# A change to a kernel

A Trainium2 kernel in raw Bass. Each change is traced through the code before it is run; then its result is given, and at the end why.

## The inputs

From the reference program:

~~~python
D_MODEL = 1024
BATCH = 1
SEQ = 256
DEPTH = 2
PLE_DIM = 256
DIFF_HEADS = 8
DIFF_HEAD_DIM = 64
DIFF_V_DIM = 2 * DIFF_HEAD_DIM
MLA_HEADS = 8
MLA_Q_RANK = 384
MLA_KV_RANK = 256
MLA_NOPE_DIM = 64
MLA_ROPE_DIM = 32
MLA_V_DIM = 64
ROPE_THETA = 10000.0
REL_BUCKETS = 32
REL_MAX_DIST = 128
DENSE_FF = 2816
N_EXPERTS = 8
TOP_K = 2
EXPERT_FF = 3584
EXPERT_BLOCK = 128
Q_BLOCK = 128
EPS = 1e-5
DEEPNORM_ALPHA = (2.0 * DEPTH) ** 0.25
DEEPNORM_BETA = (8.0 * DEPTH) ** -0.25
N_DENSE = (DEPTH + 1) // 2
N_MOE = DEPTH // 2
DIFF_Q_COLS = DIFF_HEADS * 2 * DIFF_HEAD_DIM
DIFF_K_COLS = DIFF_HEADS * 2 * DIFF_HEAD_DIM
DIFF_V_COLS = DIFF_HEADS * DIFF_V_DIM
GATE_COLS = 2 * D_MODEL
IN_SIZES = (DIFF_Q_COLS, DIFF_K_COLS, DIFF_V_COLS, MLA_Q_RANK, MLA_KV_RANK, MLA_ROPE_DIM, GATE_COLS)
IN_SPLIT_IDX = [sum(IN_SIZES[:j + 1]) for j in range(len(IN_SIZES) - 1)]
IN_COLS = sum(IN_SIZES)
D_FF = 2816
A_CHUNK = 128
A_GROUPS = 4
A_GROUP_DIM = 128
B_WINDOW = 128
C_HEADS = 4
def setup_inputs(seed=0):
    out = dict(first_inputs(seed))
    for name, value in second_inputs(seed + 1).items():
        if name != "x":
            out[name + "_2"] = value
    return out
def setup_inputs(seed=0):
    import zlib
    import numpy as np
    out = dict(_drawn_inputs(seed))
    spreads = {}
    factors = {'mla_kv_norm_g': 3.198, 'attn_sinks_2': 3.117, 'b_gate': 4.577}
    for name, (base, spread) in spreads.items():
        noise = np.random.default_rng([zlib.crc32(name.encode()), seed]).standard_normal(out[name].shape)
        drawn = base * np.exp(spread * noise) if base else spread * noise
        out[name] = __import__('jax').numpy.asarray(drawn.astype(out[name].dtype))
    for name, factor in factors.items():
        out[name] = (out[name] * factor).astype(out[name].dtype)
    return out
~~~

## The kernel

This version passes the check below. Parts that the changes do not touch are left out, as marked.

~~~python
import math
from contextlib import ExitStack
import numpy as np
import concourse.bass as bass
from concourse import mybir
F32 = mybir.dt.float32
I32 = mybir.dt.int32
U32 = mybir.dt.uint32
ALU = mybir.AluOpType
ACT = mybir.ActivationFunctionType
AX = mybir.AxisListType.X
P = 128
SEQ = 256
HALVES = SEQ // P
D = 1024
KT = D // P
LAYERS = 2
ALPHA = (2.0 * LAYERS) ** 0.25
LN_EPS, RMS_EPS = 1e-5, 1e-6
HEADS = 8
DENSE_FF, EXPERT_FF, EXPERTS = 2816, 3584, 8
Q_RANK, KV_RANK, ROPE, NOPE, MLA_V = 384, 256, 32, 64, 64
HALF_ROPE = ROPE // 2
MLA_QK = NOPE + ROPE
LATENT = Q_RANK + KV_RANK + ROPE
BUCKETS, MAX_DIST = 32, 128
MAPS1 = HEADS + HEADS // 2
MAPS2 = HEADS // 2
PAIRS1 = HEADS // 2
BIAS_JOBS = 4
BLOCK_ROWS = P // BUCKETS
GROUPS1 = P // BLOCK_ROWS
LAM_INIT = [0.8 - 0.6 * math.exp(-0.3 * i) for i in range(LAYERS)]
MAGIC = 1.5 * 2.0 ** 23
TWO_PI = (6.28125, 0.0019350051879882812, 3.019916050561733e-07)
PI_DOWN = 3.1415925
D_FF = 2816
A_GROUPS = 4
C_HEADS, C_V = 4, 256
SWA_DIM = 64
FF_STEP = 256
UNIT = 3 * KT * FF_STEP
UP = 2 * KT * FF_STEP
GEMM = KT * 512
SLOTS = 4
FFN_STEPS = DENSE_FF // FF_STEP
DOWN_UNITS = (FFN_STEPS + 1) // 2
FOLDS_AHEAD = 2 * 7
FFN_UNITS = FFN_STEPS + DOWN_UNITS
EXPERT_UNIT = 3 * KT * P
EXPERT_UP = 2 * KT * P
# ... lines 52 to 57 stand in the diff
BLOCK2 = MOE_START
LAYER2 = 2 * FFN_UNITS + MIX2
FFN2_START = BLOCK2 + FFN_UNITS + MIX2
DENSE = 0
assert DENSE_FF == D_FF and LAYER2 % SLOTS == 0 and EXPERT_UNITS % ROUND == 0 and ROUND * EXPERT_UNIT <= SLOTS * UNIT
MAP = P + 2 * P
NEG = -1e30
COLS1 = dict(b_gate=0, subln=16, q_norm=17, kv_norm=20)
COLS2 = dict(ffn1=0, mix=8, b_gate=16, v_norm=40, ret=44, ffn2=52)
N_COLS1, N_COLS2 = 22, 60
START_LOADS = 8
CAP = 5 * SEQ * 2 // EXPERTS // 4
GROUPS = 2
STRIP = P // GROUPS
def t5_thresholds():
    n = np.arange(0, 4 * MAX_DIST)
    exact = BUCKETS // 2
    ratio = np.maximum(n, 1).astype(np.float32) / np.float32(exact)
    large = exact + (np.log(ratio) / np.float32(math.log(MAX_DIST / exact)) * np.float32(BUCKETS - exact)).astype(np.int32)
    bucket = np.where(n < exact, n, np.minimum(large, BUCKETS - 1))
    return [int(np.argmax(bucket >= b)) for b in range(1, BUCKETS)]
def order(*names):
    return {name: i for i, name in enumerate(names)}
def attention_order(maps, between, name):
    out = []
    for i in range(maps + 3):
        out += [f"{name}{n}" for n in between[i]]
        if i < maps:
            out.append(f"scores{i}")
        if 0 <= i - 2 < maps:
            out.append(f"turn{i - 2}")
        if 0 <= i - 3 < maps:
            out.append(f"values{i - 3}")
    return out
def spread(*counts):
    ends = np.cumsum(counts)
    return [range(end - count, end) for end, count in zip(ends, counts)]
C_GATES = spread(0, 0, 1, 0, 1, 0, 0)
SEVENS = order("a_u", "b_q", "c_q", "c_k", "c_v0", "c_v1", "c_g0", "c_g1", "gate_a0", "gate_a1", "gate_b0", "gate_b1", "gate_c0", "gate_c1",
               "branch_c0", "branch_c1")
def ended(*names):
    return [part for name in names for part in (name, f"{name}_end")]
GATES1 = spread(1, 1, 1, 1, 1, 1, 1, 1, 1, 2, 2, 2, 1, 0, 0)
QKV_SEVENS = order("dq0", "dq1", "dk0", "dk1", "dv0", "dv1")
def halves_of(*names):
    return [part for name in names for part in (name, f"{name}_end")]
JOBS1 = [order(
# ... lines 105 to 108 left out
    "ple_proj0", "ple_proj1", "x_turn1", *last) for with_bias, last in (
# ... lines 110 to 150 left out
        self.sem, self.per = sem, per
# ... lines 152 to 158 left out
def build(nc, a, out):
    with ExitStack() as ctx:
        def sb(name, words, dtype=F32):
            return ctx.enter_context(nc.sbuf_tensor(name, [P, words], dtype))
        ring = sb("weight_ring", SLOTS * UNIT)
# ... lines 164 to 171 left out
        routing = sb("routing", HALVES * EXPERTS * 8)
# ... lines 173 to 191 left out
        extra = [ring[:, n * UNIT + GEMM:(n + 1) * UNIT] for n in range(SLOTS)]
# ... lines 193 to 214 left out
        reached = [ring[:, n * UNIT + GEMM:n * UNIT + GEMM + 4 * MAP].rearrange("p (c k) -> p c k", c=4) for n in range(2)]
        bias_rows = [ring[:, n * UNIT + GEMM:n * UNIT + GEMM + 4 * MAP].rearrange("p (r k) -> p r k", r=4) for n in range(2, 4)]
# ... lines 217 to 226 left out
        gate1 = [ring[:, n * UNIT + GEMM:(n + 1) * UNIT].rearrange("p (k t) -> p k t", k=KT) for n in range(2)]
# ... lines 228 to 231 left out
        router = view(60, KT * EXPERTS + EXPERTS + 3 * P)
# ... lines 233 to 285 left out
        slot_of, pick = (view(24 + n * 2 * EXPERTS / 256, 2 * EXPERTS, "p (h e) -> p h e", h=HALVES) for n in range(2))
        mask = routing[:, 64:80].rearrange("p (h e) -> p h e", h=HALVES)
        mask2 = routing[:, 80:96].rearrange("p (h e) -> p h e", h=HALVES)
        top_gate = routing[:, 48:64].rearrange("p (h e) -> p h e", h=HALVES)
        def new(name):
            return ctx.enter_context(nc.semaphore(name))
        loaded = [new(f"slot{i}_loaded") for i in range(SLOTS)]
        unit_used = new("unit_used")
        start_loaded = new("start_loaded")
        x_loaded = [new(f"x_part{i}_loaded") for i in range(KT // 2)]
        once = Signals(new, "once_", consts=3, setup=19, lam_sum=1, lam_exp=1, trig=2, bias=HEADS, ind=2 + 2 * GROUPS1, bias_moved=2 * BIAS_JOBS * 16,
                       tables_loaded=16, sinks=LAYERS, tops=6, top_exp=1, pick=10, masked=5, slotted=2,
                       row_loaded=16, g=2, stored=32)
        def attention(jobs):
            return dict(biased=2 * jobs, maxed=2 * jobs, negated=jobs, exped=4 * jobs, inverse=jobs,
                        weighed=4 * jobs, turned=jobs, values=jobs)
        f = Signals(new, "first_", full=len(JOBS1[0]), eps_added=7, **attention(MAPS1), lam_weight=8,
                    latent=2, latent_sq=4, latent_rs=2, latent_n=4, cqT=3, ckvT=2, q_rows=2, kv_rows=4, rope_tmp=16,
                    kcat=4, q_rot=4, qT=2, kT=2, qkv_copied=6, o_sq=4, o_rs=1, o_n=2, oT=2,
                    bias_rows=BIAS_JOBS, gate=16, sigmoid=16, m_tmp=2, mT=4, mix=2, ln_stats=8, ln_aggr=4, ln_rs=4, ln_n=4, x=4,
                    norm_rows=32, turned_x=4, ple_loaded=32, ple_rows=2, ple_sig=2, embedded=4)
        s = Signals(new, "second_", full=len(JOBS2), eps_added=9, **attention(MAPS2), sink_diff=4, sink_exp=4, sink_added=4,
                    params=32, sq=6, rs=6, n=6, turned_act=24, turned_dve=24, av=1, av_sq=2, av_rs=1, av_n=2, ws=1, uT=1,
                    ya_tmp=4, yaT=1, bkv=3, bk_moved=32, cqw=1, ckw=1, cg=1, scT=4, state=1,
                    o_stats=8, o_aggr=8, o_rs=2, o_n=8, yc=2, ycT=8, gate=24, m_tmp=4, mT=6, mix=2,
                    mix_tokens=8, mix_weights=4 * len(SEVENS), first_copied=len(SEVENS), merged=7 * len(SEVENS))
        qkv = Signals(new, "qkv_", summed=4 + 4 * len(QKV_SEVENS), merged=7 * len(QKV_SEVENS))
        moe = Signals(new, "expert_", hidden=EXPERT_UNITS, silu=EXPERT_UNITS, gated=EXPERT_UNITS, taken=4)
        expert_loaded = [new(f"expert_unit{q}_loaded") for q in range(ROUND)]
        expert_used = new("expert_unit_used")
        route = Signals(new, "route_", hot=2, turned=1, gathered=1, columns=1, copied_act=2, copied_dve=3,
                        y_turned=2, scattered=2, cleared=1)
        ffn = Signals(new, "ffn_", hidden=1, silu=2 * FFN_STEPS + 1, gated=FFN_STEPS + 1, token_sum=4, weight_sum=4 * (FFN_STEPS - 1),
                      folded=7 * (FFN_STEPS - 1), down_sum=8 * FFN_STEPS, paired=FFN_STEPS - 4, summed=7, taken=11)
        def slot(c, k_tiles, width):
            base = (c % SLOTS) * UNIT
            return ring[:, base:base + k_tiles * width].rearrange("p (k n) -> p k n", k=k_tiles)
        def landed(c, turns):
            return loaded[c % SLOTS], 16 * (c // SLOTS + 1) + 16 * turns
        def up_weights(c):
            return slot(c, 2 * KT, FF_STEP).rearrange("p (m k) n -> p m k n", m=2)
        def down_weights(c0, p):
            base = (c0 + FFN_STEPS + p // 2) % SLOTS * UNIT + p % 2 * 2 * D
            return ring[:, base:base + 2 * D].rearrange("p (i n) -> p i n", i=2)
        def up_group(u, j, m):
            at = j * SEQ + m * P
            return psum[:, 4 * (1 - u % 2) + at // 512, at % 512:at % 512 + P]
        def up_groups(u, j):
            at = j * SEQ
# ... lines 335 to 343 stand in the diff
        def early_gate():
            return banks(JOBS1[1], "rank")[:, 1]
        def banks(jobs, name):
            b = 2 * FIXED_PAIR.get(name, jobs[name] % 4)
            return psum[:, b:b + 2]
        def merged(l, name):
            return s["merged"].by(l, 7 * SEVENS[name] + 7)
        def mix_weights(name, j):
            n = SEVENS[name]
            return extra[2 * (n % 2) + j // 2][:, j % 2 * GEMM // 4:(j % 2 + 1) * GEMM // 4]
        def mix_terms(name):
            if name in ("c_g0", "c_g1"):
                return cg_terms
            return early_terms if SEVENS[name] < SEVENS["gate_a0"] else late_terms
        def qkv_merged(name):
            return qkv["merged"].by(0, 7 * QKV_SEVENS[name] + 7)
        def qkv_weights(name, j):
            n = QKV_SEVENS[name]
            return extra[2 * (n % 2) + j // 2][:, j % 2 * GEMM // 4:(j % 2 + 1) * GEMM // 4]
        block = ctx.enter_context(nc.Block())
        @block.sync
        def _(sp):
            def load(c, turns, source, words=GEMM):
                if not (isinstance(turns, int) and c + SLOTS * turns < SLOTS):
                    sp.wait_ge(unit_used, c - SLOTS + 1 + SLOTS * turns)
                base = (c % SLOTS) * UNIT
                sp.dma_start(ring[:, base:base + words], source).then_inc(loaded[c % SLOTS], 16)
            def load_ffn(name, n, c0, turns):
                for u in range(FFN_STEPS):
                    load(c0 + u, turns, a[name + "_up"][(n * FFN_STEPS + u) * P:(n * FFN_STEPS + u + 1) * P, :])
                for d in range(DOWN_UNITS):
                    words = 2 * D * min(2, FFN_STEPS - 2 * d)
                    load(c0 + FFN_STEPS + d, turns, a[name + "_down"][(n * DOWN_UNITS + d) * P:(n * DOWN_UNITS + d + 1) * P, 0:words], words)
            for i in range(KT // 2):
                for place, name, words in ((arena, "xT", 2 * SEQ), (ring, "first_wide", 2 * 512)):
                    last = i == KT // 2 - 1 and name == "first_wide"
                    sp.dma_start(place[:, i * words:(i + 1) * words], a[name][0:P, i * words:(i + 1) * words]).then_inc(loaded[0] if last else x_loaded[i], 16)
            narrow = {1: ("latent1", KT * (LATENT - 512)), 8: ("w_uq", 3 * 768), 9: ("w_ukv", 2 * D), MIX1: ("ple_proj", 2 * D)}
            c = 0
            for l in range(LAYERS):
                wide = 0
                for u in range(MIX1 + PLE):
                    if c == 0:
                        wide += 1
                    elif u in narrow:
                        name, words = narrow[u]
                        load(c, 0, a[name][l * P:(l + 1) * P, :], words)
                    else:
                        at = l * 18 + (33 - wide if l == 1 and wide >= 16 else wide)
                        load(c, 0, a["first_wide"][at * P:(at + 1) * P, :])
                        wide += 1
                    c += 1
                    if c == 2:
                        sp.wait_ge(start_loaded, 16 * START_LOADS)
                    if c == SLOTS:
                        sp.dma_start(x_rows[:], a["x_rows"][:, :]).then_inc(start_loaded, 16)
# ... lines 400 to 412 stand in the diff
                with sp.Fori(0, ROUNDS) as g:
                    load_round(e, g)
            sp.wait_ge(expert_used, EXPERTS * EXPERT_UNITS)
            for l in range(LAYERS):
                turns = l * (LAYER2 // SLOTS)
                load_ffn("ffn1", l, BLOCK2, turns)
                for view_, name in ((wsT, "spatial_w"), (bs, "spatial_b")):
                    sp.dma_start(view_, a[name][bass.ds(l * P, P), :].rearrange("p (g t) -> p g t", g=A_GROUPS)).then_inc(s["params"].sem, 16)
                wide = 0
                for u in range(MIX2):
                    c = BLOCK2 + FFN_UNITS + u
                    if u == 3:
                        load(c, turns, a["swa_kv"][bass.ds(l * P, P), :], KT * 256)
                    else:
                        load(c, turns, a["second_wide"][bass.ds((l * (MIX2 - 1) + wide) * P, P), :])
                        wide += 1
                load_ffn("ffn2", l, FFN2_START, turns)
            sp.wait_ge(*s["mix"].by(LAYERS - 1))
            sp.dma_start(last_row, a["final_norm"][:, :]).then_inc(once["row_loaded"].sem, 16)
            for h in range(HALVES):
                sp.wait_ge(*once["g"].by(0, h + 1))
                sp.dma_start(out[h * P:(h + 1) * P, :], xn[:, h]).then_inc(once["stored"].sem, 16)
            sp.wait_ge(*once["stored"].by(0))
        @block.gpsimd
        def _(pool):
            def root(sig, l, name, added, o, mean, eps):
                at = 2 * HEADS * (1 if eps == LN_EPS else 2)
                nc.gpsimd.tensor_tensor(out=o, in0=mean, in1=consts[:, at:at + o.shape[1]], op=ALU.add).then_inc(sig["eps_added"].sem, 1)
                pool.wait_ge(*sig["eps_added"].by(l, added))
                nc.gpsimd.tensor_tensor(out=o, in0=o, in1=consts[:, 0:o.shape[1]], op=ALU.pow).then_inc(sig[name].sem, 1)
            def latent_roots(l):
                for n in range(2):
                    pool.wait_ge(*f["latent_sq"].by(l, 2 * n + 2))
                    root(f, l, "latent_rs", n + 1, rs[:, 2 * n:2 * n + 2], sq[:, 2 * n:2 * n + 2], LN_EPS)
            def half_root(l, n, h, added):
                pool.wait_ge(*s["sq"].by(l, 2 * n + h + 1))
                root(s, l, "rs", added, rs[:, h:h + 1], sq[:, h:h + 1], RMS_EPS)
            def layernorm_root(l, n, h):
                pool.wait_ge(*f["ln_aggr"].by(l, 2 * n + h + 1))
                root(f, l, "ln_rs", 4 + 2 * n + h, rs[:, h:h + 1], mean_var[:, h:h + 1, 1], LN_EPS)
            for n, value in enumerate((-0.5, LN_EPS, RMS_EPS)):
                nc.gpsimd.memset(consts[:, 2 * HEADS * n:2 * HEADS * (n + 1)], value).then_inc(once["consts"].sem, 1)
            pool.wait_ge(*once["consts"].by(0))
            for l in range(LAYERS):
                latent_roots(l)
                if l == 0:
                    pool.wait_ge(*once["bias"].by(0))
# ... lines 460 to 497 left out
        def _(pe):
            open_units = [0]
            def count_unit(m):
                if open_units[0]:
                    m.then_inc(unit_used, open_units[0])
# ... lines 503 to 522 left out
            def turn_rows(jobs, name, source, tiles, first):
                for n in range(tiles):
                    for h in range(HALVES):
                        m = pe.transpose(pair(jobs, name)[:, n * SEQ + h * P:n * SEQ + (h + 1) * P],
                                         source[:, h, first + n * P:first + (n + 1) * P], ident[:])
# ... lines 528 to 544 left out
            def network(which, c0, turns, begin=None, finish=None):
                def whole_unit():
# ... lines 547 to 549 left out
                    for h in range(1 if begin is None else HALVES):
# ... lines 551 to 553 left out
                        for i in range(2):
# ... lines 555 to 561 left out
                            if h == 1 or begin is None:
                                if i == 0:
                                    mm.then_inc(ffn["hidden"].sem, 1)
                                else:
                                    mm.then_inc(unit_used, 1)
                def up_unit(u, q, t):
# ... lines 568 to 587 left out
                    mm.then_inc(unit_used, 1)
                whole_unit()
                pe.wait_ge(*ffn["token_sum"].by(which))
                with pe.Fori(0, 2) as g:
                    for q in range(1, 1 + SLOTS):
                        up_unit(SLOTS * g + q, q, turns + g)
                for u in (FFN_STEPS - 2, FFN_STEPS - 1):
                    up_unit(u, u, turns)
                def down(p, name):
                    b, first, second = down_weights(c0, p), hidden[:, 2 * p], hidden[:, 2 * p + 1]
                    t, hs = down_sum[p % 4], hidden_sum[p % 4]
                    lo, hi = slice(0, 512), slice(512, D)
                    bank, lhs, rhs = dict(
                        P1=(2, first[:, 0:P], b[:, 0, lo]), P6=(3, hs[:, 1], t[:, 1]), P2=(0, second[:, 0:P], b[:, 1, lo]),
                        P7=(1, hs[:, 2], t[:, 2]), P5=(4, hs[:, 0], t[:, 0]), P3=(5, hs[:, 3], b[:, 1, hi]),
                        P4=(7, second[:, P:SEQ], t[:, 3]))[name]
                    return pe.matmul(psum[:, bank], lhs, rhs, start=p == 0, stop=p == FFN_STEPS - 1, skip_group_check=True)
                for p in range(FFN_STEPS - 4):
                    pe.wait_ge(*landed(c0 + FFN_STEPS + p // 2, turns))
                    pe.wait_ge(*ffn["down_sum"].by(which, 8 * p + 8))
                    for name in ("P1", "P6", "P2", "P7", "P5", "P3", "P4"):
                        if p == 0 and name == "P5":
                            pe.wait_ge(*ffn["folded"].by(which, FOLDS_AHEAD + 7 * (FFN_STEPS - 1)))
                        m = down(p, name)
                        if name == "P1":
                            count_unit(m)
                    m.then_inc(ffn["paired"].sem, 1)
                    if p % 2 == 1:
                        end_unit()
                last = FFN_STEPS - 1
                for p in range(last - 3, last + 1):
                    pe.wait_ge(*landed(c0 + FFN_STEPS + p // 2, turns))
                    pe.wait_ge(*ffn["down_sum"].by(which, 8 * p + 8))
                    for name in ("P1", "P6", "P5", "P2", "P3"):
                        m = down(p, name)
                        if p == last:
                            m.then_inc(ffn["summed"].sem, 1)
                        elif name == "P1":
                            count_unit(m)
                for name in ("P7", "P4"):
                    down(last - 3, name)
                end_unit()
                for name in ("P7", "P4"):
                    for p in range(last - 2, last + 1):
                        if name == "P4" and p == last and finish is not None:
                            finish()
                        m = down(p, name)
                        if name == "P7" and p == last - 2:
                            count_unit(m)
                    m.then_inc(ffn["summed"].sem, 1)
                end_unit()
                end_unit()
            def gather(e):
                pe.wait_ge(*route["hot"].by(e))
                for k in range(KT):
                    for h in range(HALVES):
                        for g in range(GROUPS):
                            at = k * P + g * STRIP
                            mm = pe.matmul(psum[g * STRIP:(g + 1) * STRIP, 6 + k // 4, k % 4 * CAP:(k % 4 + 1) * CAP], X[:, h, at:at + STRIP],
                                           slots_hot[:, h, :], start=h == 0, stop=h == HALVES - 1)
                mm.then_inc(route["gathered"].sem, 1)
            def expert_rounds(e, up, down, ready=None):
# ... lines 650 to 656 stand in the diff
                        if q == 1:
                            pe.wait_ge(*route["cleared"].by(e))
                        if q > 0:
                            pe.wait_ge(*moe["gated"].by(e, ROUND * g + q))
                            down(q - 1).then_inc(expert_used, 1)
            def chosen_up(q):
                w = expert_unit(q)[:, 0:EXPERT_UP].rearrange("p (m k n) -> p m k n", m=2, k=KT)
                for m in range(2):
                    for k in range(KT):
                        for g in range(GROUPS):
                            mm = pe.matmul(psum[g * STRIP:(g + 1) * STRIP, q % 4, m * CAP:(m + 1) * CAP], w[:, m, k, g * STRIP:(g + 1) * STRIP],
                                           chosen[:, k, :], start=k == 0, stop=k == KT - 1)
                return mm
            def chosen_down(q):
                w = expert_unit(q)[:, EXPERT_UP:]
                for k in range(KT):
                    for g in range(GROUPS):
                        at = k * P + g * STRIP
                        mm = pe.matmul(psum[g * STRIP:(g + 1) * STRIP, 4 + k // 4, k % 4 * CAP:(k % 4 + 1) * CAP], w[:, at:at + STRIP],
                                       hT[:, q % 4, 0:CAP], start=False, stop=False, skip_group_check=True)
                return mm
            def expert_result(e):
                for h in range(HALVES):
                    m = pe.transpose(psum[0:CAP, 6 + h, 4 * CAP:4 * CAP + P], slots_hot[:, h, :], ident[:])
                m.then_inc(route["turned"].sem, 1)
                for n, copied in enumerate(("copied_act", "copied_dve")):
                    pe.wait_ge(*route[copied].by(e, 1))
                    for k in range(4):
                        m = pe.transpose(psum[0:CAP, n, k * P:(k + 1) * P], y_columns[:, 4 * n + k, :], ident[:])
                    m.then_inc(route["y_turned"].sem, 1)
                pe.wait_ge(*route["copied_act"].by(e))
                pe.wait_ge(*route["copied_dve"].by(e, 2))
                for h in range(HALVES):
                    for n in range(2):
                        if h == 0 and n == 1:
                            pe.wait_ge(*route["copied_dve"].by(e))
                        m = pe.matmul(psum[:, 2 + 2 * h + n], tokens_hot[0:CAP, h, :], expert_rows[0:CAP, n * 512:(n + 1) * 512], start=True, stop=True)
                    m.then_inc(route["scattered"].sem, 1)
            def whole_up(q):
                w = expert_unit(q)[:, 0:EXPERT_UP].rearrange("p (m k n) -> p m k n", m=2, k=KT)
                for m in range(2):
                    mm = product([(psum[:, q % 4, m * SEQ:(m + 1) * SEQ], w[:, m, k], xT[:, k, :]) for k in range(KT)])
                return mm
            def whole_down(q):
                w = expert_unit(q)[:, EXPERT_UP:]
                for h in range(HALVES):
# ... lines 703 to 710 left out
            def half_rows(jobs, name, lhs, half, first, turns, early, late, within=None, where=1):
                for part, ready in enumerate((early, late)):
                    pe.wait_ge(*ready)
                    for n in range(2):
                        pe.wait_ge(*landed(first + n, turns))
                        if part == 1 and n == where and within is not None:
                            within()
                        w = slot(first + n, KT, 512)
# ... lines 719 to 730 left out
            for l in range(LAYERS):
# ... lines 732 to 934 left out
                r, earlier, ones = (router[:, at:at + size] for at, size in (
                    (0, KT * EXPERTS), (KT * EXPERTS + EXPERTS, P), (KT * EXPERTS + EXPERTS + P, P)))
                r = r.rearrange("p (k e) -> p k e", k=KT)
                def route_tokens():
# ... lines 939 to 941 left out
                    for h in range(HALVES):
                        m = row_product(o[:, h * EXPERTS:(h + 1) * EXPERTS], r, KT, EXPERTS, xT, h)
                    m.then_inc(f["full"].sem, 1)
                def rank_tokens():
# ... lines 946 to 948 left out
                    pe.matmul(o[:, 0:EXPERTS], earlier, mask[:, 0, :], start=True, stop=True)
                    for i, (lhs, h) in enumerate(((earlier, 1), (ones, 0))):
                        pe.matmul(o[:, EXPERTS:2 * EXPERTS], lhs, mask[:, h, :], start=i == 0, stop=i == 1)
                    for h in range(HALVES):
                        m = pe.matmul(o[:, 2 * EXPERTS:3 * EXPERTS], ones, mask[:, h, :], start=h == 0, stop=h == 1)
# ... lines 954 to 965 left out
                else:
# ... lines 967 to 975 left out
                    gate_half(early_gate(), 1, slot(c + 1, KT, 512)).then_inc(unit_used, 1)
# ... lines 977 to 983 left out
                else:
                    assert c == MOE_START
# ... lines 986 to 988 left out
                    with pe.If(most <= CAP):
                        with pe.Fori(0, EXPERTS) as e:
# ... lines 991 to 993 left out
                    with pe.Else():
                        with pe.Fori(0, EXPERTS) as e:
# ... lines 996 to 998 left out
            for l in range(LAYERS):
                J = JOBS2
                turns = l * (LAYER2 // SLOTS)
# ... lines 1002 to 1182 left out
        def _(act):
# ... lines 1184 to 1189 left out
            def network_silus(which, c0, turns):
                for i in range(2):
                    if i == 0:
                        act.wait_ge(*ffn["hidden"].by(which))
                    else:
                        act.wait_ge(unit_used, c0 + 1 + SLOTS * turns)
                    nc.scalar.activation(silus[0][:, i, :], psum[:, whole_unit_bank(which) + i, 0:SEQ], ACT.Silu).then_inc(ffn["silu"].sem, 1)
                for u in range(1, FFN_STEPS):
                    act.wait_ge(unit_used, c0 + u + 1 + SLOTS * turns)
# ... lines 1199 to 1206 left out
            def expert_silus(e, tokens):
                with act.Fori(0, ROUNDS) as g:
                    for q in range(ROUND):
                        act.wait_ge(*moe["hidden"].by(e, ROUND * g + q + 1))
                        nc.scalar.activation(sil[:, q % 2, 0:tokens], psum[:, q % 4, 0:tokens], ACT.Silu).then_inc(moe["silu"].sem, 1)
            def expert_result(e):
                act.wait_ge(expert_used, EXPERT_UNITS * (e + 1))
# ... lines 1214 to 1232 left out
            for l in range(LAYERS):
# ... lines 1234 to 1321 left out
                else:
                    act.wait_ge(unit_used, MOE_START)
# ... lines 1324 to 1328 left out
                else:
                    act.wait_ge(*once["slotted"].by(0))
                    most = act.value_load(busiest[0:1, 0:1], min_val=0, max_val=SEQ)
                    with act.If(most <= CAP):
                        with act.Fori(0, EXPERTS) as e:
# ... lines 1334 to 1336 left out
                    with act.Else():
                        with act.Fori(0, EXPERTS) as e:
# ... lines 1339 to 1341 left out
            for l in range(LAYERS):
# ... lines 1343 to 1359 left out
                network_silus(2 * l + 1, BLOCK2, l * (LAYER2 // SLOTS))
# ... lines 1361 to 1428 left out
                network_silus(2 * l + 2, FFN2_START, l * (LAYER2 // SLOTS))
# ... lines 1430 to 1435 left out
        def _(dve):
# ... lines 1437 to 1452 left out
            def sum_weights(which, c0, turns, u, parts):
                w, o = up_weights(c0 + u), weight_sum[u % 2]
                low, high = (slice(kk * KT // 2, (kk + 1) * KT // 2) for kk in range(2))
                first, second = slice(0, P), slice(P, 2 * P)
                before = 4 * (u - 1)
                for part in parts:
                    if part == 0:
                        dve.wait_ge(*landed(c0 + u, turns))
                        if u > 2:
                            dve.wait_ge(unit_used, c0 + u - 1 + SLOTS * turns)
                        v.tensor_tensor(o[:, 0], w[:, :, low, second], w[:, :, high, second], ALU.add).then_inc(ffn["weight_sum"].sem, 1)
                    elif part == 1:
                        v.tensor_tensor(o[:, 2], w[:, :, low, first], w[:, :, low, second], ALU.subtract).then_inc(ffn["weight_sum"].sem, 1)
                    elif part == 2:
                        dve.wait_ge(*ffn["weight_sum"].by(which, before + 1))
                        v.tensor_tensor(o[:, 1], o[:, 0], w[:, :, low, first], ALU.subtract).then_inc(ffn["weight_sum"].sem, 1)
                    else:
                        dve.wait_ge(*ffn["weight_sum"].by(which, before + 3))
                        v.tensor_tensor(o[:, 3], w[:, :, high, first], o[:, 1], ALU.subtract).then_inc(ffn["weight_sum"].sem, 1)
            def sum_tokens(which):
                low, high = (slice(kk * KT // 2, (kk + 1) * KT // 2) for kk in range(2))
                first, second = slice(0, P), slice(P, SEQ)
                v.tensor_tensor(token_sum[:, 0], xT[:, low, second], xT[:, low, first], ALU.subtract).then_inc(ffn["token_sum"].sem, 1)
# ... lines 1476 to 1479 left out
                v.tensor_tensor(token_sum[:, 3], token_sum[:, 1], xT[:, high, first], ALU.subtract).then_inc(ffn["token_sum"].sem, 1)
# ... lines 1481 to 1503 left out
            def sum_pair(which, c0, turns, p):
                b, t, hs = down_weights(c0, p), down_sum[p % 4], hidden_sum[p % 4]
                first, second = hidden[:, 2 * p], hidden[:, 2 * p + 1]
# ... lines 1507 to 1513 left out
                v.tensor_tensor(hs[:, 0], first[:, P:SEQ], second[:, P:SEQ], ALU.add).then_inc(ffn["down_sum"].sem, 1)
                v.tensor_tensor(t[:, 2], b[:, 1, hi], b[:, 0, hi], ALU.subtract).then_inc(ffn["down_sum"].sem, 1)
                v.tensor_tensor(hs[:, 2], first[:, 0:P], first[:, P:SEQ], ALU.subtract).then_inc(ffn["down_sum"].sem, 1)
                dve.wait_ge(*ffn["down_sum"].by(which, done + 2))
                v.tensor_tensor(t[:, 1], b[:, 1, hi], t[:, 0], ALU.subtract).then_inc(ffn["down_sum"].sem, 1)
                v.tensor_tensor(hs[:, 1], hs[:, 0], first[:, 0:P], ALU.subtract).then_inc(ffn["down_sum"].sem, 1)
# ... lines 1520 to 1544 left out
            def add_half(which, h, place, scale, part=None):
                P6, P5, P2, P3, P7, P4 = (psum[:, bank] for bank in (3, 4, 0, 5, 1, 7))
                u2, u4, u3, last, p1 = (result_sum[:, j] for j in range(5))
                low, high = place[:, h, 0:512], place[:, h, 512:]
                if h == 0:
# ... lines 1550 to 1560 left out
                    v.tensor_tensor(last, u4, P3, ALU.add).then_inc(ffn["taken"].sem, 1)
                    dve.wait_ge(*ffn["taken"].by(which, 5))
                    scaled_add(high, last, scale)
                elif part != 1:
# ... lines 1565 to 1567 left out
                    v.tensor_tensor(last, u3, P5, ALU.add).then_inc(ffn["taken"].sem, 1)
                    dve.wait_ge(*ffn["taken"].by(which, 8))
                    scaled_add(high, last, scale)
# ... lines 1571 to 1575 left out
            def map_slots(slots):
                slot_number = router[:, KT * EXPERTS + EXPERTS + 2 * P:]
# ... lines 1578 to 1581 left out
            def expert_tiles(e, tokens, apart):
                with dve.Fori(0, ROUNDS) as g:
                    for q in range(ROUND):
                        dve.wait_ge(*moe["silu"].by(e, ROUND * g + q + 1))
                        v.tensor_tensor(hT[:, q % 4, 0:tokens], sil[:, q % 2, 0:tokens], psum[:, q % 4, apart:apart + tokens], ALU.mult).then_inc(moe["gated"].sem, 1)
                dve.wait_ge(expert_used, EXPERT_UNITS * (e + 1))
            def add_result(e, bank, h):
                for n in range(2):
                    part = R[:, h, 512 * n:512 * n + 512]
                    v.scalar_tensor_tensor(out=part, in0=psum[:, bank + 2 * h + n], scalar=pick[:, h, bass.ds(e, 1)],
                                           in1=part, op0=ALU.mult, op1=ALU.add).then_inc(moe["taken"].sem, 1)
            def expert_result(e, finish=None):
# ... lines 1594 to 1596 left out
                if finish is None:
                    map_slots(lambda h: slot_of[:, h, bass.ds(e + 1, 1)])
# ... lines 1599 to 1645 left out
            for l in range(LAYERS):
# ... lines 1647 to 1665 left out
                def sum_qkv_tokens():
                    low, high = (slice(kk * KT // 2, (kk + 1) * KT // 2) for kk in range(2))
                    first, second = slice(0, P), slice(P, SEQ)
                    dve.wait_ge(*f["turned_x"].by(0))
                    v.tensor_tensor(qkv_tokens[:, 0], xT[:, low, second], xT[:, low, first], ALU.subtract).then_inc(qkv["summed"].sem, 1)
# ... lines 1671 to 1674 left out
                    v.tensor_tensor(qkv_tokens[:, 3], qkv_tokens[:, 1], xT[:, high, first], ALU.subtract).then_inc(qkv["summed"].sem, 1)
# ... lines 1676 to 1695 left out
                def merge_qkv(name):
                    n, i = QKV_SEVENS[name], int(name[2])
                    start, end = (pair(J, half).rearrange("p (j n) -> p j n", j=4) for half in (name, f"{name}_end"))
                    u2, u3, u4, first = (qkv_terms[:, j] for j in range(4))
# ... lines 1700 to 1711 left out
                    v.tensor_tensor(u2, first, start[:, 2], ALU.add).then_inc(qkv["merged"].sem, 1)
                    merged_part(first, start[:, 1], 0, 0)
# ... lines 1714 to 1866 left out
                else:
                    dve.wait_ge(*f["full"].by(l, J["route"] + 1))
                    v.tensor_copy(logit, pair(J, "route")[:, 0:HALVES * EXPERTS].rearrange("p (h e) -> p h e", h=HALVES)).then_inc(once["tops"].sem, 1)
# ... lines 1870 to 1881 left out
                    iota = router[:, KT * EXPERTS:KT * EXPERTS + EXPERTS]
# ... lines 1883 to 1900 left out
                    v.scalar_tensor_tensor(out=slot_of, in0=o[:, 0:2 * EXPERTS].rearrange("p (h e) -> p h e", h=HALVES),
                                           scalar=1.0, in1=mask, op0=ALU.add, op1=ALU.mult).then_inc(once["slotted"].sem, 1)
                    v.tensor_reduce(top_gate[:, 0, 0:1], o[:, 2 * EXPERTS:3 * EXPERTS], AX, ALU.max).then_inc(once["pick"].sem, 1)
# ... lines 1904 to 1920 left out
                    with dve.If(most <= CAP):
                        with dve.Fori(0, EXPERTS - 1) as e:
# ... lines 1923 to 1926 left out
                        expert_tiles(EXPERTS - 1, CAP, CAP)
                        expert_result(EXPERTS - 1, first_half)
                    with dve.Else():
                        clear_accumulators(512, 4)
                        with dve.Fori(0, EXPERTS) as e:
# ... lines 1932 to 1945 left out
            for l in range(LAYERS):
                J = JOBS2
                turns = l * (LAYER2 // SLOTS)
# ... lines 1949 to 1973 left out
                def sum_mix_tokens(o, x, done):
                    low, high = (slice(kk * KT // 2, (kk + 1) * KT // 2) for kk in range(2))
                    first, second = slice(0, P), slice(P, SEQ)
                    v.tensor_tensor(o[:, 0], x[:, low, second], x[:, low, first], ALU.subtract).then_inc(s["mix_tokens"].sem, 1)
# ... lines 1978 to 1981 left out
                    v.tensor_tensor(o[:, 3], o[:, 1], x[:, high, first], ALU.subtract).then_inc(s["mix_tokens"].sem, 1)
# ... lines 1983 to 2001 left out
                def merge(name, place, by_rows=False):
                    n = SEVENS[name]
                    start, end = (pair(J, half).rearrange("p (j n) -> p j n", j=4) for half in (name, f"{name}_end"))
                    u2, u3, u4, first = (mix_terms(name)[:, j] for j in range(4))
# ... lines 2006 to 2015 left out
                    v.tensor_tensor(u2, first, start[:, 2], ALU.add).then_inc(s["merged"].sem, 1)
                    plus(None, first, start[:, 1], 0, 0)
# ... lines 2018 to 2167 left out
                if l + 1 < LAYERS:
                    following = (2 * l + 3, BLOCK2, turns + LAYER2 // SLOTS, 1)
# ... lines 2170 to 2187 left out
def causal_map():
    q, k = np.arange(P)[:, None], np.arange(P)[None, :]
    own = np.where(k <= q, 0.0, NEG)
    return np.concatenate([own, np.zeros((P, P)), own], axis=1).astype(np.float32)
def window_map():
    q, k = np.arange(P)[:, None], np.arange(P)[None, :]
    own = np.where(k <= q, q - k, -NEG)
    before = np.where(q + P - k < P, q + P - k, -NEG)
    return np.concatenate([own, before, own], axis=1).astype(np.float32)
# ... lines 2197 to 2205 left out
def tiles(w):
    k, n = w.shape
    return w.reshape(k // P, P, n).transpose(1, 0, 2).reshape(P, -1)
def column_blocks(w, width=512):
    return [tiles(w[:, i:i + width]) for i in range(0, w.shape[1], width)]
def network_units(w1, w3, w2, step=FF_STEP):
    out = []
    for i in range(0, w1.shape[1], step):
        out.append(np.concatenate([tiles(w1[:, i:i + step]), tiles(w3[:, i:i + step]), tiles(w2[i:i + step])], axis=1))
    return out
def network_weights(w1, w3, w2):
    ups = [np.concatenate([tiles(w1[:, i:i + FF_STEP]), tiles(w3[:, i:i + FF_STEP])], axis=1) for i in range(0, w1.shape[1], FF_STEP)]
    downs = np.zeros((DOWN_UNITS, P, 4 * D), np.float32)
    for d in range(DOWN_UNITS):
        part = tiles(w2[2 * d * FF_STEP:2 * (d + 1) * FF_STEP])
        downs[d, :, :part.shape[1]] = part
    return np.concatenate(ups), downs.reshape(-1, 4 * D)
def on_columns(vector):
    return vector.reshape(-1, P).T
def repeated(vector):
    return np.broadcast_to(np.asarray(vector).reshape(1, -1), (P, np.asarray(vector).size))
def grouped(positions):
    return np.repeat(np.asarray(positions).reshape(HALVES * GROUPS1, BLOCK_ROWS).T, BUCKETS, axis=0)
def block_rows(table):
    own, below = (np.zeros((BLOCK_ROWS, BUCKETS, BLOCK_ROWS, HEADS), np.float32) for _ in range(2))
    for q in range(BLOCK_ROWS):
        own[q, :, q] = table
        below[q, 1:, q] = table[:-1]
    reached_at = np.array([-3e38] + t5_thresholds(), np.float32)
    return np.concatenate([own.reshape(P, -1), below.reshape(P, -1), np.tile(reached_at, BLOCK_ROWS)[:, None]], axis=1)
def arrange(i):
    x = i["x"][0]
    w_in, wide, latent1, uq, ukv = i["w_in"], [], [], [], []
    qkv = 3 * D
    for l in range(LAYERS):
        w = w_in[l]
        latent_cols = w[:, qkv:qkv + LATENT]
        gate = w[:, qkv + LATENT:]
        wide += [tiles(latent_cols[:, :512])] + column_blocks(w[:, :qkv])
        latent1.append(tiles(latent_cols[:, 512:]))
        uq.append(tiles(i["w_uq"][l]))
        ukv.append(tiles(i["w_ukv"][l]))
        wide += column_blocks(gate) + [tiles(i["w_branch_mla"][l])] + column_blocks(i["w_branch_diff"][l])
        wide += column_blocks(i["w_out"][l]) + column_blocks(i["w_ple_gate"][l])
    dense_up, dense_down = network_weights(i["dense_w1"][0], i["dense_w3"][0], i["dense_w2"][0])
    a = dict(
        xT=tiles(np.ascontiguousarray(x.T)), x_rows=tiles(x),
# ... lines 2253 to 2259 stand in the diff
        router=np.concatenate([tiles(i["router_w"][0]), repeated(np.arange(EXPERTS, dtype=np.float32)),
                               np.triu(np.ones((P, P), np.float32), 1), np.ones((P, P), np.float32),
                               repeated(np.arange(1, P + 1, dtype=np.float32))], axis=1),
        lambdas=np.concatenate([repeated(i[n][l]) for l in range(LAYERS) for n in ("lambda_q1", "lambda_k1", "lambda_q2", "lambda_k2")], axis=1),
        positions=np.concatenate([repeated(i["positions"][0]), on_columns(i["positions"][0]), grouped(i["positions"][0])], axis=1),
        bias_tables=block_rows(i["rel_bias_table"]),
        inv_freq=repeated(np.float32(10000.0) ** (-np.arange(HALF_ROPE, dtype=np.float32) / np.float32(HALF_ROPE))),
        columns_first=np.concatenate([on_columns(i[n][l]) for l in range(LAYERS) for n in ("b_gate", "diff_subln_g", "mla_q_norm_g", "mla_kv_norm_g")], axis=1),
        identity=np.eye(P, dtype=np.float32), causal=causal_map())
    wide, kv = [], []
    cuts = np.cumsum([512, 512, 512, 128, 128, 512, 512, 1024, 1024, 3072])[:-1]
    for l in range(LAYERS):
        a_u, a_v, b_q, b_k, b_v, c_q, c_k, c_v, c_g, gate = np.split(i["w_in_2"][l], cuts, axis=1)
        kv.append(tiles(np.concatenate([b_k, b_v], axis=1)))
        for w in (a_v, a_u, b_q, c_q, c_k, c_v, c_g, gate[:, :D]):
            wide += column_blocks(w)
        wide += [tiles(i["w_branch_a_2"][l])] + column_blocks(gate[:, D:2 * D]) + [tiles(i["w_branch_b_2"][l])]
        wide += column_blocks(gate[:, 2 * D:]) + column_blocks(i["w_branch_c_2"][l]) + column_blocks(i["w_out_2"][l])
    decay, queries, keys = retention_tables()
    a.update(
        second_wide=np.concatenate(wide), swa_kv=np.concatenate(kv),
        spatial_w=np.concatenate([np.ascontiguousarray(w.transpose(2, 0, 1)).reshape(P, -1) for w in i["gmlp_w_s_2"]]),
        spatial_b=np.concatenate([repeated(b) for b in i["gmlp_b_s_2"]]),
        columns_second=np.concatenate([on_columns(i[n][l]) for l in range(LAYERS) for n in ("ffn1_norm_2", "mix_norm_2", "b_gate_2", "gmlp_v_norm_2", "ret_gn_2", "ffn2_norm_2")], axis=1),
        tables2=np.concatenate([decay, queries, window_map(), keys, repeated(np.repeat(i["attn_sinks_2"].reshape(-1), 2))], axis=1),
        final_norm=repeated(i["final_norm_2"]))
    for name in ("ffn1", "ffn2"):
        parts = [network_weights(i[name + "_w_in_2"][l][:, :D_FF], i[name + "_w_in_2"][l][:, D_FF:], i[name + "_w_out_2"][l]) for l in range(LAYERS)]
        a[name + "_up"], a[name + "_down"] = (np.concatenate([part[n] for part in parts]) for n in range(2))
    return {name: np.ascontiguousarray(array) for name, array in a.items()}
def kernel(**inputs):
    import concourse.bacc as bacc
    from concourse.bass_utils import run_bass_kernel_spmd
    arrays = arrange({name: np.asarray(value) for name, value in inputs.items()})
    nc = bacc.Bacc("TRN2", target_bir_lowering=False, num_devices=1)
    places = {name: nc.dram_tensor(f"in_{name}", x.shape, mybir.dt.from_np(x.dtype), kind="ExternalInput").ap() for name, x in arrays.items()}
    out = nc.dram_tensor("out", (SEQ, D), F32, kind="ExternalOutput").ap()
    build(nc, places, out)
    result = run_bass_kernel_spmd(nc, [{f"in_{name}": x for name, x in arrays.items()}], core_ids=[0])
    return result.results[0]["out"].reshape(1, SEQ, D)
~~~

## The check

Each version is built for the chip and then run in the instruction-level simulator with its race detector on. The run must end, and the outputs must be finite and agree with the reference within bounds. A version can fail by a data race, a semaphore race, a deadlock, NaN or inf, wrong values, a read of memory that it has not written, or a refusal by the build. The simulator fills memory that was never written with NaN and refuses most reads of bytes that still belong to an earlier tile.

## Change 1, to the kernel above

~~~diff
--- before.py
+++ after.py
@@ -52,6 +52,7 @@
 ROUND = 7
 EXPERT_UNITS = EXPERT_FF // P
 ROUNDS = EXPERT_UNITS // ROUND
+EXPERT_LOADS = ((0, 1), (2, 3), (4, 5), (6, 6))
 MIX1, PLE, MIX2 = 19, 3, 22
 DENSE_START = MIX1 + PLE
 MOE_START = DENSE_START + FFN_UNITS + MIX1 + PLE
@@ -335,9 +336,10 @@
             return psum[:, 4 * (1 - u % 2) + at // 512, at % 512:at % 512 + SEQ].rearrange("p (m t) -> p m t", m=2)
         def whole_unit_bank(which):
             return 4 if which == DENSE else 6
+        def expert_units(first, last):
+            return ring[:, first * EXPERT_UNIT:(last + 1) * EXPERT_UNIT]
         def expert_unit(q):
-            at = (2 * (MOE_START % SLOTS) + q) % (2 * SLOTS) * EXPERT_UNIT
-            return ring[:, at:at + EXPERT_UNIT]
+            return expert_units(q, q)
         def pair(jobs, name):
             b = 2 * FIXED_PAIR.get(name, jobs[name] % 4)
             return psum[:, b:b + 2].rearrange("p b n -> p (b n)")
@@ -400,13 +402,14 @@
                 if l == 0:
                     load_ffn("dense", 0, c, 0)
                     c += FFN_UNITS
-            for q in range(ROUND):
-                sp.wait_ge(unit_used, MOE_START - SLOTS + 1 + q // 2)
-                sp.dma_start(expert_unit(q), a["experts"][q * P:(q + 1) * P, :]).then_inc(expert_loaded[q], 16)
+            for first, last in EXPERT_LOADS:
+                sp.wait_ge(unit_used, MOE_START - SLOTS + 1 + last // 2)
+                sp.dma_start(expert_units(first, last), a["experts"][0:P, first * EXPERT_UNIT:(last + 1) * EXPERT_UNIT]).then_inc(expert_loaded[first], 16)
             def load_round(e, g):
-                for q in range(ROUND):
-                    sp.wait_ge(expert_used, ROUND * (ROUNDS * e + g) + q - ROUND + 1)
-                    sp.dma_start(expert_unit(q), a["experts"][bass.ds((e * EXPERT_UNITS + ROUND * g + q) * P, P), :]).then_inc(expert_loaded[q], 16)
+                for first, last in EXPERT_LOADS:
+                    sp.wait_ge(expert_used, ROUND * (ROUNDS * e + g) + last - ROUND + 1)
+                    sp.dma_start(expert_units(first, last), a["experts"][bass.ds((e * ROUNDS + g) * P, P), first * EXPERT_UNIT:(last + 1) * EXPERT_UNIT]).then_inc(
+                        expert_loaded[first], 16)
             with sp.Fori(1, ROUNDS) as g:
                 load_round(0, g)
             with sp.Fori(1, EXPERTS) as e:
@@ -650,7 +653,9 @@
                 with pe.Fori(0, ROUNDS) as g:
                     for q in range(ROUND + 1):
                         if q < ROUND:
-                            pe.wait_ge(expert_loaded[q], 16 * (ROUNDS * e + g + 1))
+                            for first, last in EXPERT_LOADS:
+                                if q == first:
+                                    pe.wait_ge(expert_loaded[first], 16 * (ROUNDS * e + g + 1))
                             if q == 0 and ready is not None:
                                 pe.wait_ge(*ready.by(e))
                             up(q).then_inc(moe["hidden"].sem, 1)
@@ -2253,7 +2258,8 @@
         first_wide=np.concatenate(wide), latent1=np.concatenate(latent1), w_uq=np.concatenate(uq), w_ukv=np.concatenate(ukv),
         ple_proj=np.concatenate([tiles(w) for w in i["w_ple_proj"]]),
         dense_up=dense_up, dense_down=dense_down,
-        experts=np.concatenate([u for e in range(EXPERTS) for u in network_units(i["expert_w1"][0, e], i["expert_w3"][0, e], i["expert_w2"][0, e], P)]),
+        experts=np.concatenate([np.concatenate(units[g:g + ROUND], axis=1) for units in (
+            network_units(i["expert_w1"][0, e], i["expert_w3"][0, e], i["expert_w2"][0, e], P) for e in range(EXPERTS)) for g in range(0, EXPERT_UNITS, ROUND)]),
         pT=np.concatenate([tiles(np.ascontiguousarray(p[0].T)) for p in i["p"]]),
         ln_mix=np.concatenate([np.concatenate([repeated(i["ln_mix_g"][l]), repeated(i["ln_mix_b"][l])], axis=1) for l in range(LAYERS)]),
         ln_ffn=np.concatenate([np.concatenate([repeated(i["ln_ffn_g"][l]), repeated(i["ln_ffn_b"][l])], axis=1) for l in range(LAYERS)]),
~~~

### Trace

1. The diff, hunk by hunk.
 - Constants: `EXPERT_LOADS = ((0, 1), (2, 3), (4, 5), (6, 6))` is added.
 - `expert_unit(q)` loses its rotation by `MOE_START % SLOTS`. The new `expert_units(first, last)` is a `ring` range starting at `first * EXPERT_UNIT`.
 - Sync queue, first round: seven DMAs become four, each waiting on `unit_used` and incrementing `expert_loaded[first]`.
 - `load_round`: the same grouping, waiting on `expert_used`.
 - Tensor queue: waits on `expert_loaded[q]` only where q is a first.
 - `arrange`: `experts` goes from unit rows to round rows.

2. Numbers. `UNIT` = 3*8*256 = 6144 words and `EXPERT_UNIT` = 3*8*128 = 3072, half a slot. `FFN_STEPS` = 11, `DOWN_UNITS` = 6, `FFN_UNITS` = 17. `DENSE_START` = 19+3 = 22 and `MOE_START` = 22+17+19+3 = 61, so `MOE_START % SLOTS` = 1. The ring has 4*6144 = 24576 words; units 0 to 6 end at 21504, in bounds.

3. The DRAM layout. `network_units(..., P)` gives 28 arrays of [128, 1024+1024+1024] per expert. Slices at g = 0, 7, 14, 21, joined on axis 1, give [128, 21504], stacked by expert. The row block of expert e, round g is (4e+g)*128, which matches `bass.ds((e * ROUNDS + g) * P, P)`. The columns `first * EXPERT_UNIT` to `(last+1) * EXPERT_UNIT` match the ring range word for word. The first load takes rows 0:P, which is e=0, g=0. Source and destination shapes agree, 6144 columns for pairs and 3072 for the last. This closes.

4. Does any product read an expert unit before it lands? For q=1 the tensor queue waits on nothing new, but its wait at q=0 was for `expert_loaded[0]` at 16*(4e+g+1), and that DMA carries units 0 and 1. Likewise 3 rides on 2 and 5 on 4. The Trainium skill's DMA page says only the full 16 means all data landed; the thresholds are full multiples: 16 at e=0, g=0; 32 at g=1; 16*32 = 512 at e=7, g=3. One DMA per semaphore per round gives the same total. Can two DMAs on one semaphore be in flight together? The reload of (0,1) at e=0, g=1 waits for `expert_used` >= 7*1+1-6 = 2, after unit 1's down product, which needed the earlier load landed. They cannot overlap.

5. Steady rewrites. For (2,3) at g=1 the threshold is 7+3-6 = 4, units 0 to 3 used. For (6,6) it is 7. At e=7, g=3 the (6,6) threshold is 7*31+0+7 = 217+0 with last-6 = 0 and ROUND*(31) = 217, so 217 exactly (the +7 just written is wrong: 217 + 6 - 7 + 1 = 217). The g=1 value for (6,6) is by the same formula 7. Each wait covers the later unit of its pair. No cycle either: the down product of unit 1 runs at q=2 after `up(2)`, whose load (2,3) of the same round needs only the previous round's unit 3.

6. The first round over the old contents of the ring. Ordinary unit c lies in slot c % 4. The last four before the experts are 57 (slot 1), 58 (slot 2), 59 (slot 3), 60 (slot 0). In the earlier version expert unit 0 began at (2+0)*3072 = 6144, slot 1, and the wait `MOE_START - SLOTS + 1 + q // 2` = 58 says unit 57 is used. Units 2,3 sat in slot 2 with 59, units 4,5 in slot 3 with 60, and unit 6 in slot 0 with 61. Threshold and slot agreed.

7. The same table for the new version. (0,1) writes words 0 to 6143, all of slot 0, after `unit_used` >= 61-4+1+0 = 58. (2,3) writes slot 1 after 59: unit 57 is done, safe. (4,5) writes slot 2 after 60: unit 58 is done, safe. (6,6) writes the first half of slot 3 after 61: unit 59 is done, safe. Slot 0 remains: its occupant is unit 60, whose use is counted only by the value 61.

8. Is unit 60 really loaded there and read late? In the layer loop the second layer covers c = 39 to 60, and u = 21 at c = 60 is not in `narrow`, so `load(c, 0, a["first_wide"]...)` writes words 0 to 4095 of slot 0. It waits for `unit_used` >= 60-4+1 = 57. The next ring DMA on the queue is expert pair (0,1), waiting only for 58. That increment concerns unit 57 and says nothing about unit 60.

9. Might the counter be batched so that 58 is never seen before unit 60 is used? `count_unit` can add several open units at once, and the lines that open them are partly left out. The printed route branch has `gate_half(early_gate(), 1, slot(c + 1, KT, 512)).then_inc(unit_used, 1)`, a single increment on a product of a gate unit. The c of that line is not printed, but the pre-expert weight units each carry a count, and batching would have to make 57 through 60 one increment for the wait to protect slot 0. The earlier distinct thresholds 58 to 61 do not prove separate increments, yet that printed +1 on the second gate unit shows the last gate unit is counted alone, so at least the total 60 precedes its use.

10. What overlaps. First, the two DMAs write slot 0 words 0 to 4095, and the skill's DMA page states that DMAs through the same engine or queue are not ordered; only the completion semaphore orders them. The sync queue never waits for `loaded[0]` between them. Second, the tensor queue reads unit 60 from slot 0 with nothing after `landed(60)` holding off the expert write. Slot 0 words 4096 to 6143 also hold `gate1[0]` and `extra[0]`; their last users are in lines left out.

11. Could the run stop earlier for another reason? The expert pair's wait of 58 is met, unit 60's load is issued before it, and `loaded[0]` still gets its increment, so no hang. The new slices are plain contiguous SBUF ranges in bounds, legal for a hardware queue. Later, block 2 loads wait for all `EXPERTS * EXPERT_UNITS` = 224 uses, covering every expert unit wherever it lies.

12. Weighing. Layout, round thresholds and landing waits close. The first load of (0,1) does not: it targets slot 0 under a threshold made for slot 1. Wrong gate values could follow from overwritten weights, but the unordered accesses come first and do not depend on the schedule. The forecast is a data race on slot 0 of the weight ring.

Verdict before the run: it fails with a data race (chance of passing: 3 in 100).

### Result

The version failed with a data race.

~~~text
RaceCondition: Single-core race (core 0)
WRITE(weight_ring) without proper synchronization with prior op WRITE(weight_ring) that updates slot0_loaded to 256, but this WRITE only waited on slot0_loaded >= 240. Both are SDMA packets (numbered per (queue, engine) ring, over the whole run, in the order their producers registered them): prior is packets on HWDGE queue of SP (qSPDynamicHW) engines 0,1,2,3,4,5,6,7,8,9,10,11,12,13,14,15 (#68 on engine 0); current is packets on HWDGE queue of SP (qSPDynamicHW) engines 0,1,2,3,4,5,6,7,8,9,10,11,12,13,14,15 (#69 on engine 0): same ring (engine 0), but no packet from #68 up to (not including) #6 [cut]
Prior Instruction I-178 :  SP DMACopy wait:S[unit_used]>=57 out=[dt.float32@weight_ring_set:[[24576, 128], [1, 4096]]] in=[dt.float32@in_first_wide_set+17825792:[[4096, 128], [1, 4096]]] queue=qSPDynamicHW mode=Copy oob_is_err=True cce_op=AluOpType.bypass single_packet=False ant_dge_precooked=True  update:S[slot0_loaded]+=16
Current Instruction I-180 :  SP DMACopy wait:S[unit_used]>=58 out=[dt.float32@weight_ring_set:[[24576, 128], [1, 6144]]] in=[dt.float32@in_experts_set:[[21504, 128], [1, 6144]]] queue=qSPDynamicHW mode=Copy oob_is_err=True cce_op=AluOpType.bypass single_packet=False ant_dge_precooked=True  update:S[expert_unit0_loaded]+=16
~~~

## Trying a fix

Steps 7 and 8 found this: I-178 is unit 60's load, whose 16th `slot0_loaded` increment gives 256, and I-180 is pair (0,1), waiting for 58. The engine range is cut. The lost rotation in `expert_units` must return, making slots match the thresholds again.

~~~diff
--- before.py
+++ after.py
@@ -338,5 +338,6 @@
             return 4 if which == DENSE else 6
         def expert_units(first, last):
-            return ring[:, first * EXPERT_UNIT:(last + 1) * EXPERT_UNIT]
+            at = (2 * (MOE_START % SLOTS) + first) % (2 * SLOTS) * EXPERT_UNIT
+            return ring[:, at:at + (last + 1 - first) * EXPERT_UNIT]
         def expert_unit(q):
             return expert_units(q, q)
~~~

The pairs now start at half slots 2, 4 and 6, and unit 6 at 0, so the waits 58 to 61 cover units 57 to 60. The rotation is even, so no pair wraps; the last ends at word 24576. Single units resolve to the same places as the pairs. The grouped DMAs keep every threshold of the passing version or a later one, and step 5 found no cycle. A second fault in left-out lines is the remaining risk, and a small one. Chance of passing: 95 in 100.

The patched version passed the check.

The run confirms the forecast: the patched version passed, with unit 6 back in slot 0 behind wait 61; it was not run on a chip. What the message cuts is the range of packets, not of engines: engines 0 to 15 are printed in full. The patch cures the fault and keeps the four grouped loads, the round-row layout and the waits on the first unit of each group. It gives up only the plain start at word 0. `expert_unit` needs no mending, since it calls `expert_units`.

## Why change 1 failed

The rule is that the first write into a ring range has to wait for the use of that range's last occupant. Before the change, the rotation by `MOE_START % SLOTS` tied each expert slot to the ordinary unit that its `unit_used` threshold counted.

A chip is exposed too: the Trainium skill's DMA page says DMAs on one queue are not ordered in their writes, and unit 60's weights could be overwritten before their product reads them (not run).

The trace in hindsight. The forecast of a data race on slot 0 was right. Steps 7 and 8 decided it, and both hold.

False: step 5's "7*31+0+7 = 217+0"; `ROUND * 31 + 6 - 7 + 1` is 217, as the step itself then corrects. Not fully supported by the print: step 9's "that printed +1 on the second gate unit shows the last gate unit is counted alone"; the `c` there is not printed, so the line by itself does not name unit 60. Step 9 rested on left-out lines and a guess; the message settles its doubt, since the wait for 58 gave the expert load only 240 of `slot0_loaded`. The second overlap in step 10, the tensor read of unit 60, is not named by the message; the patched version puts unit 6 there after 61.

To carry over. When a change moves a buffer's start inside a ring shared with earlier loads, recompute which earlier unit last occupied each new range and compare its number with the wait threshold of the first write there; DMAs on one queue do not order their writes.
